# A change to a kernel

A Trainium2 kernel in raw Bass. Each change is traced through the code before it is run; then its result is given, and at the end why.

## The inputs

From the reference program:

~~~python
D_MODEL = 1024
BATCH = 1
SEQ = 256
DEPTH = 2
MEM_LEN = 256
A_HEADS = 4
A_HEAD_DIM = 64
A_WIDTH = A_HEADS * A_HEAD_DIM
CHUNK = 128
MLA_HEADS = 8
MLA_NOPE = 64
MLA_ROPE = 32
MLA_V = 64
Q_LORA = 256
KV_LORA = 128
MLA_WIDTH = MLA_HEADS * MLA_V
Q_BLOCK = 128
ROPE_BASE = 10000.0
C_WIDTH = 256
CONV_W = 3
D_WIDTH = 256
POOL_WINDOWS = (2, 4, 8, 16)
D_GROUP = D_WIDTH // len(POOL_WINDOWS)
MIX_WIDTH = A_WIDTH + MLA_WIDTH + C_WIDTH + D_WIDTH
P_A = 2 * A_WIDTH
P_B = Q_LORA + KV_LORA + MLA_ROPE
P_C = 3 * C_WIDTH
P_D = D_WIDTH
P_IN = P_A + P_B + P_C + P_D
X_HEADS = 4
X_HEAD_DIM = D_MODEL // X_HEADS
N_EXPERTS = 16
N_GROUPS = 4
EXPERTS_PER_GROUP = N_EXPERTS // N_GROUPS
TOP_K = 2
D_FF_EXPERT = 256
ALPHA = (2 * DEPTH) ** 0.25
BETA = (8 * DEPTH) ** -0.25
EPS = 1e-6
kernel_name = "hybrid_headgroup_deepnorm_moe_trunk"
~~~

The reference program's inputs, by name, type and shape:

~~~text
x: float32 [1, 256, 1024]
mem: float32 [1, 256, 1024]
positions: int32 [1, 256]
w_in: float32 [2, 1024, 1952]
gmlp_v_norm_g: float32 [2, 256]
gmlp_w_s: float32 [2, 4, 128, 128]
gmlp_b_s: float32 [2, 4, 128]
mla_q_norm_g: float32 [2, 256]
mla_w_uq: float32 [2, 256, 768]
mla_kv_norm_g: float32 [2, 128]
mla_w_ukv: float32 [2, 128, 1024]
conv_w: float32 [2, 3, 256]
pool_w: float32 [2, 4, 64, 64]
pool_scale: float32 [2, 256]
w_out: float32 [2, 1280, 1024]
ln1_g: float32 [2, 1024]
ln1_b: float32 [2, 1024]
xattn_wq: float32 [2, 1024, 1024]
xattn_wk: float32 [2, 1024, 1024]
xattn_wv: float32 [2, 1024, 1024]
xattn_wo: float32 [2, 1024, 1024]
ln2_g: float32 [2, 1024]
ln2_b: float32 [2, 1024]
router_w: float32 [1024, 16]
router_b: float32 [16]
moe_w_gate: float32 [2, 16, 1024, 256]
moe_w_up: float32 [2, 16, 1024, 256]
moe_w_down: float32 [2, 16, 256, 1024]
ln3_g: float32 [2, 1024]
ln3_b: float32 [2, 1024]
~~~

## The kernel

This version passes the check below. Parts that the changes do not touch are left out, as marked.

~~~python
from contextlib import ExitStack
import numpy as np
import concourse.bass as bass
from concourse import mybir
F32 = mybir.dt.float32
F32R = mybir.dt.float32r
BF16 = mybir.dt.bfloat16
I32 = mybir.dt.int32
ALU = mybir.AluOpType
ACT = mybir.ActivationFunctionType
AX_X = mybir.AxisListType.X
P = 128
# ... lines 13 to 19 left out
X_HEADS = 4
N_GROUPS, PER_GROUP = 4, 4
# ... lines 22 to 32 left out
RAW_SLOTS = 6
# ... lines 34 to 45 left out
def ring_jobs():
    jobs = [(f"xa{i}", "dve") for i in range(4)]
    jobs += [("cq", "act"), ("ckv", "dve"), ("v", "act"), ("ssq", "dve"), ("ssk", "dve"), ("u", "act"),
             ("rb0", "dve"), ("b", "act")]
    jobs += [("qn0", "act"), ("qn1", "act"), ("qr", "dve"), ("qrs", "dve"), ("kn0", "act"), ("kn1", "act"),
             ("vv0", "act"), ("vv1", "act")]
    jobs += [("s0", "act"), ("s1", "act"), ("c", "act"), ("s2", "act"), ("s3", "act"), ("wst", "act"), ("h", "act"),
             ("pt0", "act"), ("pt1", "act"), ("s4", "act"), ("s5", "act"), ("d", "act")]
    jobs += [(f"mt{i}", "dve") for i in range(4)]
    jobs += [("pv0", "dve"), ("xk0", "act"), ("mix", "dve"), ("pt2", "act"), ("pt3", "act"), ("s6", "act"),
             ("s7", "act"), ("xk1", "act"), ("pv1", "dve"), ("pt4", "act"), ("pt5", "act"), ("xk2", "act"),
             ("yd", "dve"), ("pv2", "dve"), ("pt6", "act"), ("pt7", "act"), ("pv3", "dve"), ("xk3", "act")]
# ... lines 58 to 65 stand in the diff
    return jobs
def hybrid_trunk_kernel(nc, x, mem, positions, w_in, gmlp_v_norm_g, gmlp_w_s, gmlp_b_s, mla_q_norm_g,
                        mla_w_uq, mla_kv_norm_g, mla_w_ukv, conv_w, pool_w, pool_scale, w_out, ln1_g,
                        ln1_b, xattn_wq, xattn_wk, xattn_wv, xattn_wo, ln2_g, ln2_b, router_w, router_b,
                        moe_w_gate, moe_w_up, moe_w_down, ln3_g, ln3_b, rope_freq, rope_sign, pool_inv, pair_order, out):
    _, SEQ, D = x.shape
    DEPTH = w_in.shape[0]
    E = router_w.shape[1]
    T = SEQ // P
    DC = D // P
    MIX = w_out.shape[1]
    YC = MIX // P
    FF = moe_w_gate.shape[3]
    QL = mla_w_uq.shape[1]
    ALPHA = float((2 * DEPTH) ** 0.25)
    assert T == 2 and DC == 8 and YC == 10 and FF == 256 and E == 16 and QL == 256
# ... lines 82 to 84 left out
    while MISC % 4:
        raise AssertionError(f"{MISC} ring jobs: the banks must come round with the layer")
# ... lines 87 to 94 left out
        by = JOBS[i][1]
# ... lines 96 to 99 left out
    def used(u, l):
        return l * UNITS + (u + 1 + SPLIT_SLOTS)
    def split(u, l):
        return l * UNITS + (u + 1 + RAW_SLOTS)
    with ExitStack() as ctx:
        def sb(name, shape, dt=F32):
            return ctx.enter_context(nc.sbuf_tensor(name, shape, dt))
        def sem(name):
            return ctx.enter_context(nc.semaphore(name))
# ... lines 109 to 111 left out
        X = sb("X", [P, T, D])
        x_hi = sb("x_hi", [P, DC, SEQ], F32R)
        x_lo = sb("x_lo", [P, DC, SEQ], F32R)
        mem_kT = sb("mem_kT", [P, T * D])
        y_hi = sb("y_hi", [P, YC, SEQ], F32R)
# ... lines 117 to 130 left out
        ident = sb("ident", [P, P])
# ... lines 132 to 134 left out
        order = sb("order", [P, 2, PER_GROUP, PER_GROUP])
        pinv = sb("pinv", [P, 2, PAD + 1])
        rw = sb("rw", [P, 3 * P], F32R)
        rw_hi, rw_lo = (rw[:, i * P:(i + 1) * P].rearrange("p (c e) -> p c e", c=DC) for i in range(2))
# ... lines 139 to 151 left out
        before = sb("before", [P, P])
        slots = sb("slots", [P, P], BF16)
        place = sb("place", [P, T, N_GROUPS])
# ... lines 155 to 190 left out
        kT = mem_kT[:].rearrange("p (c n) -> p c n", c=DC)
        xv = at(2048, T, D)
        qT = at(4096, DC, SEQ)
# ... lines 194 to 200 left out
        precede = at(4352, 8, PER_GROUP * PER_GROUP)
        precede2 = at(4480, 8, PER_GROUP * PER_GROUP)
        w_third = [rounded("w_third_hi", 6000, 2048), rounded("w_third_lo", 8048, 2048)]
        xn_hi = rounded("xn_hi", 0, T, DC, P)
        xn_lo = rounded("xn_lo", 2048, T, DC, P)
        s_t = at(4096, 2, FF)
        s_th = wsT[:].rearrange("p a b -> p (a b)").rearrange("p (a b) -> p a b", a=2)
        to_token = rounded("to_token", 4608, N_GROUPS, SEQ)
        ang = at(2048, 4, SEQ)
        pos_i = at(3072, SEQ)
        rwraw = at(3328, DC, E)
        ring = ctx.enter_context(nc.psum_tensor("ring", [P, 4, 512], F32))
        quad = ctx.enter_context(nc.psum_tensor("quad", [P, 4, 512], F32))
        def bank(name):
# ... lines 215 to 220 stand in the diff
        hi_done = sem("hi_done")
        split_done = sem("split_done")
        unit_used = sem("unit_used")
        misc_ready = sem("misc_ready")
        act_emptied = sem("act_emptied")
        dve_emptied = sem("dve_emptied")
        quad_free = sem("quad_free")
        quad_v = sem("quad_v")
        ident_ready = sem("ident_ready")
        sp_passed = sem("sp_passed")
        pe_passed = sem("pe_passed")
        act_passed = sem("act_passed")
# ... lines 233 to 238 stand in the diff
        ln_read = sem("ln_read")
        ln_var = sem("ln_var")
        ln_rstd = sem("ln_rstd")
        x_ready = sem("x_ready")
        ws_masked = sem("ws_masked")
# ... lines 244 to 268 left out
        slots_ready = sem("slots_ready")
        gathered = sem("gathered")
        gath_hi = sem("gath_hi")
        gath_lo = sem("gath_lo")
        slot_gated = sem("slot_gated")
        to_token_done = sem("to_token_done")
# ... lines 275 to 280 stand in the diff
        moe_tanh = sem("moe_tanh")
        h_ready = sem("h_ready")
        rope_arg = sem("rope_arg")
        rope_sined = sem("rope_sined")
        rwhi = sem("rwhi")
# ... lines 286 to 288 left out
        def gate_unit(k):
            return U_MOE + (2 * k if k < 2 else 3 * k - 2)
        def up_unit(k):
            return U_MOE + (1 if k == 0 else 3 * k)
        def down_unit(k):
            return U_MOE + 3 * k + 5 if k < E - 2 else UNITS - E + k
# ... lines 295 to 302 left out
        KV_PIECES = ((slice(0, 160), slice(0, 160)), (slice(160, 176), slice(144, 160)), (slice(176, 192), slice(128, 144)))
        def kv_views(dst):
            return (dst[:, 1 % SPLIT_SLOTS, 0:DC * KV_COLS].rearrange("p (k n) -> p k n", k=DC),
                    raw[:, 1 % RAW_SLOTS, 0:DC * 160].rearrange("p (k n) -> p k n", k=DC))
        @block.sync
        def _(sp):
            def load(u, l, src, shape, i=0):
                sp.wait_ge(split_done, split(u, l) - RAW_SLOTS + i)
                sp.sem_inc(sp_passed, 1)
                n = int(np.prod(shape))
                dst = raw[:, u % RAW_SLOTS, 0:n].rearrange("p (a b) -> p a b", a=shape[0])
                sp.dma_start(dst, src).then_inc(raw_full[u % RAW_SLOTS], 16)
            def by_columns(w, c0, n):
                return w[:, c0:c0 + n].rearrange("(p c) n -> p c n", c=DC)
            def expert(l, e, what, u, i):
                if what == "d":
                    load(u, l, moe_w_down[l, e].rearrange("(c p) n -> p c n", p=P), (2, D), i)
                else:
                    w = moe_w_gate if what == "g" else moe_w_up
                    load(u, l, w[l, e].rearrange("(p c) n -> p c n", c=DC), (DC, FF), i)
            with nc.allow_non_contiguous_dma(reason="small vectors, one element a partition"):
                sp.dma_start(pos_i.bitcast(I32), positions[0].partition_broadcast(P)).then_inc(pre_full, 16)
                sp.dma_start(freq[:, 0:1], rope_freq.rearrange("(p a) -> p a", a=1)).then_inc(pre_full, 16)
# ... lines 326 to 332 stand in the diff
                    n = 160 if name == "ckv" else 256
                    load(u, l, by_columns(w_in[l], first[name], n), (DC, n))
                for i in range(K_EARLY):
                    load(K_UNITS[i], l, by_columns(xattn_wk[l], 256 * i, 256), (DC, 256))
                for i, (c0, n) in enumerate(OUT_CHUNKS):
                    src = w_out[l, c0 * P:(c0 + n) * P, :].rearrange("(c p) n -> p c n", p=P)
                    load(U_OUT + i, l, src, (n, D))
                for i in range(K_EARLY, 4):
                    load(K_UNITS[i], l, by_columns(xattn_wk[l], 256 * i, 256), (DC, 256))
                for i in range(4):
                    load(U_V + i, l, xattn_wv[l].rearrange("(p c) n -> p c n", c=DC)[:, 2 * i:2 * i + 2, :], (2, D))
                for i in range(4):
                    load(U_Q + i, l, by_columns(xattn_wq[l], 256 * i, 256), (DC, 256))
# ... lines 346 to 348 left out
                for k in range(2):
                    expert(l, k, "g", gate_unit(k), 0)
                    expert(l, k, "u", up_unit(k), 0)
                with sp.Fori(0, STEPS) as i:
                    for k in (2, 3):
                        expert(l, i * 2 + k, "g", gate_unit(k), i * 6)
                        expert(l, i * 2 + (k - 2), "d", down_unit(k - 2), i * 6)
                        expert(l, i * 2 + k, "u", up_unit(k), i * 6)
                for k in (E - 2, E - 1):
                    expert(l, k, "d", down_unit(k), 0)
            for t in range(T):
                sp.wait_ge(x_ready, T + 3 * T * DEPTH - T + t + 1)
                sp.dma_start(out[0, t * P:(t + 1) * P, :], X[:, t, :]).then_inc(stored, 16)
            sp.wait_ge(stored, 16 * T)
        SMALL_LAYER = 16 * 17
        @block.gpsimd
        def _(pool):
            nc.gpsimd.memset(ident[:], 0.0)
# ... lines 367 to 371 left out
            nc.gpsimd.affine_select(out=ident[:], in_=ident[:], compare_op=ALU.not_equal, fill=1.0, base=0,
# ... lines 373 to 377 left out
            nc.gpsimd.iota(slots[:], pattern=[[1, P]], base=0, channel_multiplier=0,
# ... lines 379 to 404 left out
            for l in range(DEPTH):
# ... lines 406 to 429 left out
                for t in range(T):
                    nc.gpsimd.tensor_tensor(xn_lo[:, t], X[:, t, :].rearrange("p (q c) -> p c q", c=DC),
# ... lines 432 to 438 left out
        def _(act):
            def hi(u, l, n, i=0):
# ... lines 441 to 444 left out
                act.wait_ge(unit_used, used(slot_before(u), l) + (i * 6 if not isinstance(i, int) else 0))
                for a in range(2):
                    s = slice(a * n // 2, (a + 1) * n // 2)
                    nc.scalar.copy(unit_slot(u, 0, n)[:, s], raw[:, u % RAW_SLOTS, s]).then_inc(hi_done, 1)
            def hi_rotary(l):
                act.wait_ge(raw_full[1], l * (UNITS // RAW_SLOTS * 16) + 16)
                act.wait_ge(unit_used, used(1 - SPLIT_SLOTS, l))
                h, r = kv_views(w_hi)
                for d, sl in KV_PIECES:
                    nc.scalar.copy(h[:, :, d], r[:, :, sl])
                act.drain().then_inc(hi_done, 1)
                act.drain().then_inc(hi_done, 1)
            def move(name, l, dst, src, scale=1.0, unit=None):
                if unit is None:
                    act.wait_ge(misc_ready, misc_done(name, l))
                else:
                    act.wait_ge(unit_used, used(unit, l))
                nc.scalar.activation(dst, src, ACT.Copy, scale=scale).then_inc(act_emptied, 1)
            def x_high(name, l):
                for j in range(4):
                    act.wait_ge(misc_ready, misc_done(f"{name}{j}", l))
                    t, c = j // 2, 4 * (j % 2)
                    nc.scalar.copy(x_hi[:, c:c + 4, t * P:(t + 1) * P],
# ... lines 468 to 477 left out
                act.drain().then_inc(act_emptied, 1)
            def probs_t(h, l):
                if h >= 2:
                    act.wait_ge(misc_ready, misc_done(f"pv{h // 2 - 1}", l))
                move(f"pt{h}", l, probsT[:, h % 2, :], bank(f"pt{h}")[:, 0:384])
# ... lines 483 to 493 stand in the diff
            with act.Fori(0, DEPTH) as l:
                def ahead(u):
                    hi(u + SPLIT_SLOTS, l, size.get(u + SPLIT_SLOTS, NORMAL))
                hi(0, l, NORMAL)
                x_high("xa", l)
# ... lines 499 to 554 left out
                for t in range(T):
                    for a in range(2):
                        last = nc.scalar.copy(xv[:, t, 512 * a:512 * a + 512], quad[:, 2 * t + a, :])
                last.then_inc(quad_v, 1)
                for i in range(4):
                    move(f"xq{i}", l, qT[:, 2 * i:2 * i + 2, :], bank2(f"xq{i}"), scale=256.0 ** -0.5, unit=U_Q + i)
                    ahead(U_Q + i)
                for h in range(X_HEADS):
                    act.wait_ge(xmax_ready, l * X_HEADS + (h + 1))
                    for t in range(T):
                        nc.scalar.activation(xprobs[:, h, 256 * t:256 * t + 256],
# ... lines 566 to 575 stand in the diff
                act.wait_ge(y_ready, l * 11 + 11)
                for k in range(3):
                    hi(U_MOE + k, l, NORMAL)
                x_high("xc", l)
                move("rt0", l, logitsT, bank("rt0")[:, 0:SEQ])
                act.wait_ge(misc_ready, misc_done("rt1", l))
                nc.scalar.activation(rt[:, 1], bank("rt1")[:, 0:SEQ].rearrange("p (t e) -> p t e", t=T)[:, :, 0:E],
                                     ACT.Exp, scale=-1.0).then_inc(act_emptied, 1)
                for t in range(T):
                    last = nc.scalar.copy(xn_hi[:, t], X[:, t, :].rearrange("p (q c) -> p c q", c=DC))
                last.then_inc(xn_hi_done, 1)
                def tanh(dst, src, g_unit, i=0):
                    act.wait_ge(unit_used, used(g_unit, l) + i)
                    nc.scalar.activation(dst, src, ACT.Tanh, scale=0.5).then_inc(moe_tanh, 1)
                act.wait_ge(fits_ready, l + 1)
                act.sem_inc(act_passed, 1)
                with act.If(act.value_load(fits[0:1, 0:1], min_val=0, max_val=1)):
                    act.sem_inc(act_emptied, 8)
                    def gather_high(pair):
# ... lines 595 to 617 stand in the diff
                        hi(up_unit(k), l, NORMAL)
                        tanh(s_th[:, k % 2, :], ring[:, 0, 0:FF], gate_unit(k))
                        turned_high(k - 1)
                        hi(up_unit(k) + 1, l, NORMAL)
                        if k >= 5 and k % PER_GROUP == 1:
                            out_high(k // PER_GROUP - 1)
                        hi(up_unit(k) + 2, l, NORMAL)
                    turned_high(E - 1)
                    out_high(N_GROUPS - 1)
                with act.Else():
# ... lines 628 to 630 left out
                    tanh(m_th, ring[:, 0, :], gate_unit(0))
                    def step(k, i, e):
                        hi(up_unit(k), l, NORMAL, i)
                        act.wait_ge(dve_emptied, l * DVE_LAYER + e * 2 + (DVE_AHEAD + 2 * k - 1))
                        tanh(m_th, ring[:, 2 * (k % 2), :], gate_unit(k), i if isinstance(i, int) else i * 6)
                        hi(up_unit(k) + 1, l, NORMAL, i)
                        hi(up_unit(k) + 2, l, NORMAL, i)
                    step(1, 0, 0)
                    with act.Fori(0, STEPS) as i:
                        step(2, i, i * 2)
                        step(3, i, i * 2)
# ... lines 642 to 648 stand in the diff
                for a in range(2):
                    c = l * (2 * UNITS) + (2 * u + a + 1)
                    dve.wait_ge(hi_done, c + i * 12 if not isinstance(i, int) else c)
                    s = slice(a * n // 2, (a + 1) * n // 2)
                    last = nc.vector.tensor_tensor(unit_slot(u, 1, n)[:, s], raw[:, u % RAW_SLOTS, s],
                                                   unit_slot(u, 0, n)[:, s].bitcast(F32), ALU.subtract)
                last.then_inc(split_done, 1)
# ... lines 656 to 662 left out
            def x_low(name, l, n):
                for j in range(4):
                    dve.wait_ge(xhi_done, l * 16 + (4 * n + j + 1))
                    t, c = j // 2, 4 * (j % 2)
                    s = (slice(None), slice(c, c + 4), slice(t * P, (t + 1) * P))
                    nc.vector.tensor_tensor(x_lo[s], bank(f"{name}{j}").rearrange("p (a b) -> p a b", a=4),
                                            x_hi[s].bitcast(F32), ALU.subtract).then_inc(dve_emptied, 1)
            def split_y(c, n, src):
                nc.vector.tensor_copy(y_hi[:, c:c + n, :], src)
                dve.drain()
                nc.vector.tensor_tensor(y_lo[:, c:c + n, :], src, y_hi[:, c:c + n, :].bitcast(F32),
# ... lines 674 to 704 left out
            def layer_norm(n, l, done, count, meanwhile=(None, None)):
                def add(t):
                    for a in range(2):
                        s = slice(512 * a, 512 * a + 512)
# ... lines 709 to 719 left out
                def affine(t):
# ... lines 721 to 726 left out
                    dve.drain().then_inc(x_ready, 1)
# ... lines 728 to 734 left out
                dve.wait_ge(ln_full, l * 96 + 32 * (n + 1))
                affine(0)
                stats(1)
                if meanwhile[1]:
                    meanwhile[1]()
# ... lines 740 to 747 stand in the diff
            dve.drain()
            nc.vector.tensor_scalar(a0, a0, freq[:, 0:1], None, ALU.mult)
            dve.drain()
            nc.vector.tensor_scalar(a1, a0, 1.0 / TWO_PI, None, ALU.mult)
            dve.drain()
# ... lines 753 to 769 left out
            nc.vector.tensor_tensor(rw_lo, rwraw, rw_hi.bitcast(F32), ALU.subtract)
# ... lines 771 to 773 left out
            size = {1: DC * 160, U_OUT + 4: D, U_OUT + 5: D}
            with dve.Fori(0, DEPTH) as l:
                def split_pair(i):
                    dve.wait_ge(misc_ready, misc_done(f"pv{i}", l))
                    src = bank(f"pv{i}")[:, 0:SEQ]
                    nc.vector.tensor_copy(y_hi[:, 2 + i, :], src)
                    dve.drain()
                    nc.vector.tensor_tensor(y_lo[:, 2 + i, :], src, y_hi[:, 2 + i, :].bitcast(F32), ALU.subtract)
# ... lines 782 to 791 left out
                dve.wait_ge(unit_used, used(1, l))
# ... lines 793 to 900 left out
                halves = ((slice(0, 64), 0, pb_), (slice(64, P), 0, pc), (slice(0, 64), 1, pb_), (slice(64, P), 1, pc))
# ... lines 902 to 936 left out
                layer_norm(0, l, unit_used, used(U_K_LATE - 1, l), (lambda: (ahead(U_K_LATE - 1), ahead(U_K_LATE)), lambda: ahead(U_V)))
# ... lines 938 to 943 left out
                for h in range(X_HEADS):
# ... lines 945 to 947 left out
                for h in range(X_HEADS):
# ... lines 949 to 955 left out
                for h in range(X_HEADS):
                    dve.wait_ge(act_emptied, emptied(f"cpv{h}", l))
# ... lines 958 to 962 left out
                layer_norm(1, l, unit_used, used(U_O + 3, l))
# ... lines 964 to 976 left out
                def ranks(v, r, n):
                    N = PER_GROUP
# ... lines 979 to 993 left out
                grv = group_rank.rearrange("p (t g) -> p t g", t=T)
                four = [[PER_GROUP, 8], [1, PER_GROUP]]
# ... lines 996 to 1000 left out
                ranks(group_score, view(group_rank, [[N_GROUPS, T], [1, N_GROUPS]]), T)
# ... lines 1002 to 1004 left out
                nc.vector.tensor_tensor(view(weight, four), view(weight, four), view(group_rank, [[1, 8], [0, PER_GROUP]]),
# ... lines 1006 to 1012 left out
                dve.drain().then_inc(gates_ready, 1)
                dve.wait_ge(placed, l + 1)
                counts = bank("rt0")[:, 256:256 + 3 * N_GROUPS]
                nc.vector.tensor_copy(place[:].rearrange("p t g -> p (t g)"), counts[:, 0:T * N_GROUPS])
                nc.vector.tensor_reduce(grp[:, 0, 12:13], counts[:, T * N_GROUPS:], AX_X, ALU.max)
# ... lines 1018 to 1034 stand in the diff
                        dve.wait_ge(moe_tanh, l * E + (k + 1))
                        nc.vector.scalar_tensor_tensor(s_t[:, k % 2, :], s_th[:, k % 2, :], 1.0, ring[:, 0, 0:FF],
                                                       ALU.add, ALU.mult).then_inc(dve_emptied, 1)
                    def times_up(k):
                        dve.drain()
                        dve.wait_ge(unit_used, used(up_unit(k), l))
                        nc.vector.scalar_tensor_tensor(s_t[:, k % 2, :], s_t[:, k % 2, :], slot_gates[:, k:k + 1],
                                                       ring[:, 1, 0:FF], ALU.mult, ALU.mult).then_inc(dve_emptied, 1)
                    def turned_low(k):
                        dve.wait_ge(turned_hi, l * E + (k + 1))
# ... lines 1045 to 1052 stand in the diff
                        last.then_inc(out_split, 1)
                    gather_low(0)
                    dve.wait_ge(slot_gated, l + 1)
                    nc.vector.tensor_scalar(slot_gates[:], quad[:, 0, 0:E], 0.5, None, ALU.mult)
                    gated(0)
                    for k in range(1, E):
                        times_up(k - 1)
                        if k == E // 2:
                            gather_low(1)
                        lo(up_unit(k), l, NORMAL)
                        gated(k)
                        turned_low(k - 1)
# ... lines 1065 to 1072 stand in the diff
                    def hidden(par, gates_of, u, i, e):
                        t = m_t[:, par, :]
                        dve.wait_ge(moe_tanh, l * E + (e + 1))
                        nc.vector.scalar_tensor_tensor(t, m_th, 1.0, ring[:, 2 * par, :], ALU.add,
                                                       ALU.mult).then_inc(dve_emptied, 1)
                        dve.drain()
                        dve.wait_ge(unit_used, used(u, l) + i)
                        nc.vector.tensor_tensor(t, t, ring[:, 2 * par + 1, :], ALU.mult).then_inc(dve_emptied, 1)
# ... lines 1081 to 1084 left out
                        nc.vector.tensor_copy(y_hi[:, 2 * par:2 * par + 2, :], t2)
                        dve.drain()
                        nc.vector.tensor_tensor(y_lo[:, 2 * par:2 * par + 2, :], t2,
                                                y_hi[:, 2 * par:2 * par + 2, :].bitcast(F32),
# ... lines 1089 to 1101 left out
                    hidden(0, gate_rows(2), up_unit(2), 0, 2)
                    lo_step(3, 0)
                    with dve.Fori(1, STEPS) as i:
                        hidden(1, gate_rows(i * 2 + 1), up_unit(3) - 6, i * 6, i * 2 + 1)
                        lo_step(2, i)
# ... lines 1107 to 1113 stand in the diff
        @block.tensor
        def _(pe):
            mm = nc.tensor.matmul
            def free(name, l):
                i = INDEX[name]
# ... lines 1119 to 1124 left out
            def three(out, a_hi, a_lo, b_hi, b_lo, first, last):
                mm(out, a_hi, b_hi, start=first, stop=False)
                mm(out, a_hi, b_lo, start=False, stop=False)
                return mm(out, a_lo, b_hi, start=False, stop=last)
# ... lines 1129 to 1131 left out
            def rows_out(out, u, cols, l, n=256):
                h, lw = unit_views(u, DC, n)
                for k in range(DC):
                    r = three(out, cols(h[:, k, :]), cols(lw[:, k, :]), x_hi[:, k, :], x_lo[:, k, :], k == 0, k == DC - 1)
                return r
            def project(name, u, l, wait=True):
# ... lines 1138 to 1141 left out
                r.then_inc(unit_used, 1)
            def into_quad(a_hi, a_lo, c0, n, u, l, first, last, i=0, values=False):
                pe.wait_ge(split_done, split(u, l) + i)
                h, lw = unit_views(u, n, D)
                for t in range(T):
                    s = slice(t * P, (t + 1) * P)
                    for k in range(n):
                        for a in range(2):
                            r = three(quad[:, 2 * t + a, :], a_hi[:, c0 + k, s], a_lo[:, c0 + k, s],
                                      h[:, k, 512 * a:512 * a + 512], lw[:, k, 512 * a:512 * a + 512],
                                      first and k == 0, last and k == n - 1)
                    if last and t == 0 and not values:
                        r.then_inc(quad_ready, 1)
                r.then_inc(unit_used, 1)
            def transpose_x(name, l, n):
                for j in range(4):
# ... lines 1158 to 1160 left out
                    else:
                        pe.wait_ge(x_ready, l * (3 * T) + (n * T + t + 1))
                    o = free(f"{name}{j}", l)
                    for c in range(4):
                        src = (mem_in if name == "mt" else X)[:, t, :].rearrange("p (q c) -> p c q", c=DC)[:, c0 + c, :]
                        r = nc.tensor.transpose(o[:, c * P:(c + 1) * P], src, ident[:])
                    r.then_inc(misc_ready, 1)
            pe.sem_inc(unit_used, SPLIT_SLOTS)
            pe.wait_ge(ident_ready, 1)
            pe.sem_inc(misc_ready, PRO)
            def scores(h, l):
                o = free(f"s{h}", l)
                n0, r0 = 64 * (h % 2), 32 * (h % 4)
                for t in range(T):
                    q, k = slice(t * P, (t + 1) * P), slice(0, (t + 1) * P)
# ... lines 1176 to 1179 left out
            def probs_t(h, l):
                pe.wait_ge(probs_ready, l * MLA_HEADS + (h + 1))
                o = free(f"pt{h}", l)
                for j, c in enumerate((0, 128, 256)):
                    r = nc.tensor.transpose(o[:, c:c + 128], probs[:, h % 4, c:c + 128], ident[:])
                r.then_inc(misc_ready, 1)
            def attend(i, l):
                o = free(f"pv{i}", l)
                pe.wait_ge(act_emptied, emptied(f"pt{2 * i + 1}", l))
                for h in (2 * i, 2 * i + 1):
                    rows = slice(64 * (h % 2), 64 * (h % 2) + 64)
# ... lines 1191 to 1195 left out
            with pe.Fori(0, DEPTH) as l:
# ... lines 1197 to 1202 left out
                rows_out(o[:, SEQ:], 1, lambda v: v[:, KV_COLS - P:], l, n=KV_COLS).then_inc(unit_used, 1)
                pe.wait_ge(split_done, split(2, l))
                o = free("v", l)
                h, lw = unit_views(2, DC, 256)
                for t in range(T):
                    s = slice(t * P, (t + 1) * P)
                    for k in range(DC):
                        r = three(o[:, t * 256:(t + 1) * 256], x_hi[:, k, s], x_lo[:, k, s], h[:, k, :], lw[:, k, :],
                                  k == 0, k == DC - 1)
                r.then_inc(unit_used, 1)
# ... lines 1213 to 1223 left out
                for j in range(4):
                    r = mm(o[:, j * P:(j + 1) * P], rs[:, j:j + 1].to_broadcast([P, P]), ident[:], start=True, stop=True)
# ... lines 1226 to 1260 left out
                for h in range(A_HEADS):
                    r = nc.tensor.transpose(o[:, h * CHUNK:(h + 1) * CHUNK], ws[:, h, :], ident[:])
# ... lines 1263 to 1293 left out
                pe.sem_inc(pe_passed, 1)
                for g in range(4):
                    rows = slice(64 * (g % 2), 64 * (g % 2) + 64)
# ... lines 1297 to 1299 left out
                def out_unit(i, need):
                    c0, n = OUT_CHUNKS[i]
                    pe.wait_ge(y_ready, l * 11 + need)
                    into_quad(y_hi, y_lo, c0, n, U_OUT + i, l, i == 0, i == len(OUT_CHUNKS) - 1)
# ... lines 1304 to 1322 left out
                for h in range(X_HEADS):
                    o = free(f"cs{h}", l)
                    pe.wait_ge(act_emptied, emptied(f"xq{h}", l))
                    for t in range(T):
                        for c in range(2):
# ... lines 1328 to 1334 stand in the diff
                        for t in range(T):
                            c = 256 * m + 128 * t
# ... lines 1337 to 1342 stand in the diff
                        for m in range(2):
                            r = mm(o[:, c * SEQ:(c + 1) * SEQ], xv[:, m, 256 * h + 128 * c:256 * h + 128 * c + P],
                                   xprobsT[:, h % 2, 256 * m:256 * m + 256], start=m == 0, stop=m == 1)
                    r.then_inc(misc_ready, 1)
                for i in range(4):
                    pe.wait_ge(y_ready, l * 11 + (8 + i))
                    into_quad(y_hi, y_lo, 2 * i, 2, U_O + i, l, i == 0, i == 3)
# ... lines 1350 to 1352 left out
                for k in range(DC):
                    r = three(o[:, 0:SEQ], rw[:, k * E:k * E + P], rw[:, P + k * E:2 * P + k * E], x_hi[:, k, :],
                              x_lo[:, k, :], k == 0, k == DC - 1)
# ... lines 1356 to 1358 left out
                for t in range(T):
                    r = nc.tensor.transpose(o[:, t * P:(t + 1) * P], logitsT[:, t * P:(t + 1) * P], ident[:])
                r.then_inc(misc_ready, 1)
                pe.wait_ge(member_ready, l + 1)
                counts = bank("rt0")[:, 256:256 + 3 * N_GROUPS]
# ... lines 1364 to 1370 left out
                pe.wait_ge(fits_ready, l + 1)
                pe.sem_inc(pe_passed, 1)
                with pe.If(pe.value_load(fits[0:1, 0:1], min_val=0, max_val=1)):
                    pe.sem_inc(misc_ready, 8)
                    def gather(pair):
# ... lines 1376 to 1385 stand in the diff
                                    last = mm(o, xn_lo[:, t, 2 * r + c, :], sl, start=False, stop=t == T - 1)
                            last.then_inc(gathered, 1)
                    def project_slots(b, u, g):
                        pe.wait_ge(split_done, split(u, l))
                        h, lw = unit_views(u, DC, FF)
                        s = slice(P * (g % 2), P * (g % 2) + P)
                        for c in range(DC):
                            r = three(ring[:, b, 0:FF], x_hi[:, c, s], x_lo[:, c, s], h[:, c, :], lw[:, c, :],
                                      c == 0, c == DC - 1)
                        r.then_inc(unit_used, 1)
                    def turn(k):
                        pe.wait_ge(dve_emptied, l * DVE_LAYER + (DVE_AHEAD + 2 * (k + 1)))
                        for c in range(2):
                            r = nc.tensor.transpose(ring[:, 1, FF + c * P:FF + (c + 1) * P],
                                                    s_t[:, k % 2, c * P:(c + 1) * P], ident[:])
                        r.then_inc(turned, 1)
                    def down(k):
                        pe.wait_ge(split_done, split(down_unit(k), l))
                        pe.wait_ge(h_ready, l * E + (k + 1))
# ... lines 1405 to 1416 stand in the diff
                        for t in range(T):
                            for a in range(2):
                                for i, y in enumerate((y_hi, y_lo)):
                                    r = mm(quad[:, 2 * t + a, :], to_token[:, g, t * P:(t + 1) * P],
                                           y[:, 2 + 2 * a:4 + 2 * a, :].rearrange("p a b -> p (a b)"),
                                           start=g == 0 and i == 0, stop=g == N_GROUPS - 1 and i == 1)
# ... lines 1423 to 1428 stand in the diff
                    pe.wait_ge(gates_ready, l + 1)
                    pe.wait_ge(quad_free, l * (3 * T) + 2 * T)
                    for g in range(N_GROUPS):
                        for t in range(T):
# ... lines 1433 to 1444 stand in the diff
                            gather(1)
                            pe.wait_ge(gath_lo, l * 8 + 8)
                        elif k:
                            pe.wait_ge(dve_emptied, l * DVE_LAYER + (DVE_AHEAD + 2 * k - 1))
# ... lines 1449 to 1454 stand in the diff
                            scatter(k // PER_GROUP - 1)
                        if k >= 2:
                            down(k - 2)
                        if k:
                            pe.wait_ge(h_ready, l * E + k)
                        project_slots(1, up_unit(k), k // PER_GROUP)
# ... lines 1461 to 1463 left out
                    scatter(N_GROUPS - 1).then_inc(moe_done, 1)
                with pe.Else():
                    pe.wait_ge(gates_ready, l + 1)
                    for i in range(8):
                        o = free(f"gb{i}", l)
                        for j in range(2):
                            for t in range(T):
                                r = mm(o[:, j * SEQ + t * P:j * SEQ + (t + 1) * P],
                                       gates[:, t, 2 * i + j:2 * i + j + 1].to_broadcast([P, P]), ident[:],
                                       start=True, stop=True)
                        r.then_inc(misc_ready, 1)
                    def moe_in(b, u, i):
                        pe.wait_ge(split_done, split(u, l) + i)
                        for c in range(2):
                            r = rows_out(ring[:, b, c * SEQ:(c + 1) * SEQ], u, lambda v: v[:, c * P:(c + 1) * P], l)
                        r.then_inc(unit_used, 1)
                    def moe_down(par, u, i, e, first=False, last=False):
                        pe.wait_ge(h_ready, l * E + (e + 1))
                        into_quad(y_hi, y_lo, 2 * par, 2, u, l, first, last, i)
                    pe.wait_ge(act_emptied, emptied("gb7", l))
                    for k in range(2):
                        moe_in(2 * k, gate_unit(k), 0)
                        moe_in(2 * k + 1, up_unit(k), 0)
                    pe.wait_ge(quad_free, l * (3 * T) + 2 * T)
                    def step(k, i, e, first=False):
                        pe.wait_ge(dve_emptied, l * DVE_LAYER + e * 2 + (DVE_AHEAD + 2 * k - 2))
                        moe_in(2 * (k % 2), gate_unit(k), i)
                        moe_down(k % 2, down_unit(k - 2), i, e + (k - 2), first=first)
# ... lines 1492 to 1495 left out
                        step(2, i * 6, i * 2)
                        step(3, i * 6, i * 2)
                    moe_down(0, down_unit(E - 2), 0, E - 2)
                    moe_down(1, down_unit(E - 1), 0, E - 1, last=True)
                    pe.sem_inc(gathered, 8)
# ... lines 1501 to 1506 stand in the diff
        'xattn_wk', 'xattn_wv', 'xattn_wo', 'ln2_g', 'ln2_b', 'router_w', 'router_b', 'moe_w_gate', 'moe_w_up',
        'moe_w_down', 'ln3_g', 'ln3_b']
def shape_constants():
    half = ROPE // 2
    row = np.arange(P)
# ... lines 1512 to 1514 left out
    for g, w in enumerate(POOL_WINDOWS):
        rows = slice(64 * (g % 2), 64 * (g % 2) + 64)
        inv[rows, g // 2, 0] = 1.0 / w
        inv[rows, g // 2, 1:] = w / np.minimum(np.arange(1, PAD + 1), w)
    n = np.arange(PER_GROUP)
# ... lines 1520 to 1536 left out
~~~

## The check

Each version is built for the chip and then run in the instruction-level simulator with its race detector on. The run must end, and the outputs must be finite and agree with the reference within bounds. A version can fail by a data race, a semaphore race, a deadlock, NaN or inf, wrong values, a read of memory that it has not written, or a refusal by the build. The simulator fills memory that was never written with NaN and refuses most reads of bytes that still belong to an earlier tile.

## Change 1, to the kernel above

~~~diff
--- before.py
+++ after.py
@@ -58,8 +58,9 @@
     jobs += [(f"xb{i}", "dve") for i in range(4)]
     jobs += [(f"xq{i}", "act") for i in range(4)]
     jobs += [(f"cs{i}", "act") for i in range(4)]
+    jobs += [("cpt0", "act")]
     for i in range(4):
-        jobs += [(f"cpt{i}", "act"), (f"cpv{i}", "act")]
+        jobs += ([(f"cpt{i + 1}", "act")] if i < 3 else []) + [(f"cpv{i}", "act")]
     jobs += [(f"xc{i}", "dve") for i in range(4)]
     jobs += [("rt0", "act"), ("rt1", "act")]
     jobs += [(f"gb{i}", "act") for i in range(8)]
@@ -215,6 +216,8 @@
             return ring[:, INDEX[name] % 4, :]
         def to_slot(t):
             return (y_hi, y_lo)[t][:, 8:10, :].rearrange("p a b -> p (a b)")
+        def gather_bank(pair, r):
+            return ring[:, r % (2 if pair else 4), :]
         def bank2(name):
             return bank(name).rearrange("p (a b) -> p a b", a=2)
         raw_full = [sem(f"raw_full{i}") for i in range(RAW_SLOTS)]
@@ -233,6 +236,7 @@
         xhi_done = sem("xhi_done")
         start_full = sem("start_full")
         pre_full = sem("pre_full")
+        rw_full = sem("rw_full")
         const_full = sem("const_full")
         small_full = sem("small_full")
         ln_full = sem("ln_full")
@@ -275,6 +279,7 @@
         to_token_moved = sem("to_token_moved")
         turned = sem("turned")
         turned_hi = sem("turned_hi")
+        half_out = sem("half_out")
         out_hi = sem("out_hi")
         out_split = sem("out_split")
         moe_done = sem("moe_done")
@@ -326,7 +331,7 @@
                 sp.dma_start(freq[:, 1:2], rope_sign.rearrange("(p a) -> p a", a=1)).then_inc(pre_full, 16)
             for t in range(T):
                 sp.dma_start(X[:, t, :], x[0, t * P:(t + 1) * P, :]).then_inc(start_full, 16)
-            sp.dma_start(rwraw, router_w.rearrange("(p c) e -> p c e", c=DC)).then_inc(pre_full, 16)
+            sp.dma_start(rwraw, router_w.rearrange("(p c) e -> p c e", c=DC)).then_inc(rw_full, 16)
             with sp.Fori(0, DEPTH) as l:
                 first = {"u": 0, "v": 256, "cq": 512, "ckv": 768, "b": 928, "c": 1184, "h": 1440, "d": 1696}
                 for u, name in enumerate(IN_UNITS):
@@ -483,11 +488,13 @@
             def gelu_t(n, l):
                 act.wait_ge(gelu_arg, l * 2 + (n + 1))
                 nc.scalar.activation(th, gt, ACT.Tanh, scale=GELU_SCALE).then_inc(gelu_tanh, 1)
+            act.wait_ge(start_full, 16 * T)
+            act.sem_inc(x_ready, T)
             act.wait_ge(rope_arg, 1)
             nc.scalar.activation(rope_cos[:], ang[:, 2, :], ACT.Sin)
             nc.scalar.activation(rope_sin[:], ang[:, 3, :], ACT.Sin)
             act.drain().then_inc(rope_sined, 1)
-            act.wait_ge(pre_full, 16 * 4)
+            act.wait_ge(rw_full, 16)
             nc.scalar.copy(rw_hi, rwraw).then_inc(rwhi, 1)
             NORMAL = 2048
             size = {1: DC * 160, U_OUT + 4: D, U_OUT + 5: D}
@@ -566,10 +573,14 @@
                                              bank(f"cs{h}")[:, 256 * t:256 * t + 256], ACT.Exp,
                                              bias=smax[:, h, t:t + 1], accum_out=ssum[:, h, t:t + 1])
                     act.drain().then_inc(act_emptied, 1)
-                for h in range(X_HEADS):
+                def x_probs_t(h):
                     if h >= 2:
                         act.wait_ge(misc_ready, misc_done(f"cpv{h - 2}", l))
                     move(f"cpt{h}", l, xprobsT[:, h % 2, :], bank(f"cpt{h}"))
+                x_probs_t(0)
+                for h in range(X_HEADS):
+                    if h + 1 < X_HEADS:
+                        x_probs_t(h + 1)
                     move(f"cpv{h}", l, qT[:, 2 * h:2 * h + 2, :], bank2(f"cpv{h}"))
                 ahead(U_O)
                 ahead(U_O + 1)
@@ -595,23 +606,24 @@
                         for r in range(4):
                             act.wait_ge(gathered, l * 8 + (4 * pair + r + 1))
                             nc.scalar.copy(x_hi[:, 2 * r:2 * r + 2, :],
-                                           ring[:, r % 2, :].rearrange("p (a b) -> p a b", a=2)).then_inc(gath_hi, 1)
+                                           gather_bank(pair, r).rearrange("p (a b) -> p a b", a=2)).then_inc(gath_hi, 1)
                     def turned_high(k):
                         act.wait_ge(turned, l * E + (k + 1))
                         nc.scalar.copy(y_hi[:, k % 2, :], ring[:, 1, FF:2 * FF]).then_inc(turned_hi, 1)
                     def out_high(g):
-                        act.wait_ge(unit_used, used(down_unit(PER_GROUP * g + PER_GROUP - 1), l))
+                        act.wait_ge(half_out, l * N_GROUPS + (g + 1))
                         for a in range(2):
-                            last = nc.scalar.copy(y_hi[:, 2 + 2 * a:4 + 2 * a, :],
-                                                  ring[:, 2 + a, :].rearrange("p (a b) -> p a b", a=2))
-                        last.then_inc(out_hi, 1)
+                            if a:
+                                act.wait_ge(unit_used, used(down_unit(PER_GROUP * g + PER_GROUP - 1), l))
+                            nc.scalar.copy(y_hi[:, 2 + 2 * a:4 + 2 * a, :],
+                                           ring[:, 2 + a, :].rearrange("p (a b) -> p a b", a=2)).then_inc(out_hi, 1)
                     gather_high(0)
+                    tanh(s_th[:, 0, :], ring[:, 0, 0:FF], gate_unit(0))
                     act.wait_ge(to_token_done, l + 1)
                     for a in range(2):
                         last = nc.scalar.copy(to_token[:, 2 * a:2 * a + 2, :],
                                               ring[:, 2 + a, :].rearrange("p (a b) -> p a b", a=2))
                     last.then_inc(to_token_moved, 1)
-                    tanh(s_th[:, 0, :], ring[:, 0, 0:FF], gate_unit(0))
                     for k in range(1, E):
                         if k == E // 2:
                             gather_high(1)
@@ -642,7 +654,7 @@
                     act.sem_inc(gath_hi, 8)
                     act.sem_inc(to_token_moved, 1)
                     act.sem_inc(turned_hi, E)
-                    act.sem_inc(out_hi, N_GROUPS)
+                    act.sem_inc(out_hi, 2 * N_GROUPS)
         @block.vector
         def _(dve):
             def lo(u, l, n, i=0):
@@ -740,8 +752,6 @@
                 affine(1)
             dve.sem_inc(split_done, RAW_SLOTS)
             dve.sem_inc(dve_emptied, PRO)
-            dve.wait_ge(start_full, 32)
-            dve.sem_inc(x_ready, T)
             dve.wait_ge(pre_full, 16 * 3)
             a0, a1, a2, a3 = (ang[:, i, :] for i in range(4))
             nc.vector.tensor_copy(a0, pos_i.bitcast(I32))
@@ -1018,17 +1028,17 @@
                 dve.drain()
                 nc.vector.tensor_scalar(fits[:], grp[:, 0, 12:13], float(P), None, ALU.is_le)
                 dve.drain().then_inc(fits_ready, 1)
+                for g in range(N_GROUPS):
+                    for t in range(T):
+                        nc.vector.tensor_scalar(to_slot(t)[:, g * P:(g + 1) * P], slots[:], place[:, t, g:g + 1],
+                                                grv[:, t, g:g + 1], ALU.is_equal, ALU.mult)
+                dve.drain().then_inc(slots_ready, 1)
                 with dve.If(dve.value_load(fits[0:1, 0:1], min_val=0, max_val=1)):
-                    for g in range(N_GROUPS):
-                        for t in range(T):
-                            nc.vector.tensor_scalar(to_slot(t)[:, g * P:(g + 1) * P], slots[:], place[:, t, g:g + 1],
-                                                    grv[:, t, g:g + 1], ALU.is_equal, ALU.mult)
-                    dve.drain().then_inc(slots_ready, 1)
                     def gather_low(pair):
                         for r in range(4):
                             dve.wait_ge(gath_hi, l * 8 + (4 * pair + r + 1))
                             nc.vector.tensor_tensor(x_lo[:, 2 * r:2 * r + 2, :],
-                                                    ring[:, r % 2, :].rearrange("p (a b) -> p a b", a=2),
+                                                    gather_bank(pair, r).rearrange("p (a b) -> p a b", a=2),
                                                     x_hi[:, 2 * r:2 * r + 2, :].bitcast(F32),
                                                     ALU.subtract).then_inc(gath_lo, 1)
                     def gated(k):
@@ -1045,8 +1055,8 @@
                         nc.vector.tensor_tensor(y_lo[:, k % 2, :], ring[:, 1, FF:2 * FF], y_hi[:, k % 2, :].bitcast(F32),
                                                 ALU.subtract).then_inc(h_ready, 1)
                     def out_low(g):
-                        dve.wait_ge(out_hi, l * N_GROUPS + (g + 1))
                         for a in range(2):
+                            dve.wait_ge(out_hi, l * 2 * N_GROUPS + (2 * g + a + 1))
                             last = nc.vector.tensor_tensor(y_lo[:, 2 + 2 * a:4 + 2 * a, :],
                                                            ring[:, 2 + a, :].rearrange("p (a b) -> p a b", a=2),
                                                            y_hi[:, 2 + 2 * a:4 + 2 * a, :].bitcast(F32), ALU.subtract)
@@ -1065,8 +1075,9 @@
                         lo(up_unit(k) + 1, l, NORMAL)
                         if k >= 5 and k % PER_GROUP == 1:
                             out_low(k // PER_GROUP - 1)
+                        if k == E - 1:
+                            times_up(k)
                         lo(up_unit(k) + 2, l, NORMAL)
-                    times_up(E - 1)
                     turned_low(E - 1)
                     out_low(N_GROUPS - 1)
                 with dve.Else():
@@ -1107,7 +1118,6 @@
                         hidden(0, gate_rows(i * 2 + 2), up_unit(2), i * 6, i * 2 + 2)
                         lo_step(3, i)
                     hidden(1, gate_rows(E - 1), up_unit(E - 1), 0, E - 1)
-                    dve.sem_inc(slots_ready, 1)
                     dve.sem_inc(gath_lo, 8)
                     dve.sem_inc(out_split, N_GROUPS)
                 layer_norm(2, l, moe_done, l + 1)
@@ -1328,7 +1338,7 @@
                             r = mm(o[:, t * 256:(t + 1) * 256], qT[:, 2 * h + c, t * P:(t + 1) * P], kT[:, 2 * h + c, :],
                                    start=c == 0, stop=c == 1)
                     r.then_inc(misc_ready, 1)
-                for h in range(X_HEADS):
+                def x_probs_t(h):
                     pe.wait_ge(xprobs_ready, l * X_HEADS + (h + 1))
                     o = free(f"cpt{h}", l)
                     for m in range(2):
@@ -1337,6 +1347,10 @@
                             r = nc.tensor.transpose(o[:, c:c + P], xprobs[:, h, 256 * t + 128 * m:256 * t + 128 * m + P],
                                                     ident[:])
                     r.then_inc(misc_ready, 1)
+                x_probs_t(0)
+                for h in range(X_HEADS):
+                    if h + 1 < X_HEADS:
+                        x_probs_t(h + 1)
                     o = free(f"cpv{h}", l)
                     pe.wait_ge(act_emptied, emptied(f"cpt{h}", l))
                     for c in range(2):
@@ -1376,10 +1390,10 @@
                         for r in range(4):
                             if r < 2 and pair:
                                 pe.wait_ge(dve_emptied, l * DVE_LAYER + (DVE_AHEAD + E - 1 + r))
-                            elif r >= 2:
+                            elif pair:
                                 pe.wait_ge(gath_lo, l * 8 + (4 * pair + r - 1))
                             for c in range(2):
-                                o = ring[:, r % 2, c * 2 * P:(c + 1) * 2 * P]
+                                o = gather_bank(pair, r)[:, c * 2 * P:(c + 1) * 2 * P]
                                 for t in range(T):
                                     sl = (y_hi, y_lo)[t][:, 8 + pair, :]
                                     mm(o, xn_hi[:, t, 2 * r + c, :], sl, start=t == 0, stop=False)
@@ -1405,12 +1419,14 @@
                         if k % PER_GROUP == 0 and k:
                             pe.wait_ge(out_split, l * N_GROUPS + k // PER_GROUP)
                         h, lw = unit_views(down_unit(k), 2, D)
-                        for c in range(2):
-                            s = slice(c * P, (c + 1) * P)
-                            for a in range(2):
+                        for a in range(2):
+                            for c in range(2):
+                                s = slice(c * P, (c + 1) * P)
                                 r = three(ring[:, 2 + a, :], y_hi[:, k % 2, s], y_lo[:, k % 2, s],
                                           h[:, c, 512 * a:512 * a + 512], lw[:, c, 512 * a:512 * a + 512],
                                           k % PER_GROUP == 0 and c == 0, k % PER_GROUP == PER_GROUP - 1 and c == 1)
+                            if k % PER_GROUP == PER_GROUP - 1 and a == 0:
+                                r.then_inc(half_out, 1)
                         r.then_inc(unit_used, 1)
                     def scatter(g):
                         pe.wait_ge(out_split, l * N_GROUPS + (g + 1))
@@ -1423,6 +1439,13 @@
                             if g == N_GROUPS - 1 and t == 0:
                                 r.then_inc(quad_ready, 1) if a == 1 else None
                         return r
+                    def to_token_turns():
+                        for g in range(N_GROUPS):
+                            for t in range(T):
+                                c = (g % 2) * SEQ + t * P
+                                r = nc.tensor.transpose(ring[:, 2 + g // 2, c:c + P],
+                                                        to_slot(t)[:, g * P:(g + 1) * P].bitcast(F32), ident[:])
+                        r.then_inc(to_token_done, 1)
                     pe.wait_ge(slots_ready, l + 1)
                     pe.wait_ge(xn_lo_done, l + 1)
                     gather(0)
@@ -1433,12 +1456,6 @@
                             r = mm(quad[:, 0, 4 * g:4 * g + 4], to_slot(t)[:, g * P:(g + 1) * P].bitcast(F32),
                                    gates[:, t, 4 * g:4 * g + 4], start=t == 0, stop=t == T - 1)
                     r.then_inc(slot_gated, 1)
-                    for g in range(N_GROUPS):
-                        for t in range(T):
-                            c = (g % 2) * SEQ + t * P
-                            r = nc.tensor.transpose(ring[:, 2 + g // 2, c:c + P],
-                                                    to_slot(t)[:, g * P:(g + 1) * P].bitcast(F32), ident[:])
-                    r.then_inc(to_token_done, 1)
                     pe.wait_ge(gath_lo, l * 8 + 4)
                     for k in range(E):
                         if k == E // 2:
@@ -1449,6 +1466,8 @@
                         project_slots(0, gate_unit(k), k // PER_GROUP)
                         if k:
                             turn(k - 1)
+                        else:
+                            to_token_turns()
                         if k == 2:
                             pe.wait_ge(to_token_moved, l + 1)
                         if k >= 6 and k % PER_GROUP == 2:
@@ -1501,6 +1520,7 @@
                     pe.sem_inc(slot_gated, 1)
                     pe.sem_inc(to_token_done, 1)
                     pe.sem_inc(turned, E)
+                    pe.sem_inc(half_out, N_GROUPS)
                     pe.drain().then_inc(moe_done, 1)
 _INS = ['x', 'mem', 'positions', 'w_in', 'gmlp_v_norm_g', 'gmlp_w_s', 'gmlp_b_s', 'mla_q_norm_g', 'mla_w_uq',
         'mla_kv_norm_g', 'mla_w_ukv', 'conv_w', 'pool_w', 'pool_scale', 'w_out', 'ln1_g', 'ln1_b', 'xattn_wq',
~~~

### Trace

1. Hunks in order.
 - Ring job order becomes cpt0, cpt1, cpv0, cpt2, cpv1, cpt3, cpv2, cpv3.
 - `gather_bank(pair, r)`: four ring banks for pair 0, two for pair 1.
 - New semaphores `rw_full` and `half_out`; the rwraw DMA increments `rw_full`.
 - ACT takes over the `start_full` wait and the `x_ready` increment by T, and waits `rw_full` 16.
 - ACT cross attention: `x_probs_t(h+1)` ahead of the cpv move.
 - ACT MoE: gather banks, `out_high` in halves with one `out_hi` each, tanh 0 ahead of the to_token copy, Else increment 8.
 - DVE: start wait removed; to_slot built before the If; gather banks; `out_low` per half; `times_up(E-1)` earlier; Else `slots_ready` removed.
 - PE: cpt order, gather waits, `down` loops swapped, to_token transposes moved into k=0, Else `half_out` increment.

2. Job order. PE now issues cpt0; then (cpt1, cpv0), (cpt2, cpv1), (cpt3, cpv2), cpv3. The list gives the same order, and ACT moves in it too, so the cumulative `misc_ready` and `act_emptied` counts stay aligned. The total is still eight jobs, so MISC % 4 holds. With cpt0 at index n, the job four earlier is: cpt2 (n+3) cs3, cpv1 (n+4) cpt0, cpt3 (n+5) cpt1, cpv2 (n+6) cpv0, cpv3 (n+7) cpt2. ACT empties each of these without needing the later job, so no cycle forms.

3. Can `xprobsT[:, 0]` be overwritten by cpt2 while cpv0 reads it? ACT's `x_probs_t(2)` first waits `misc_done("cpv0")`, which the last cpv0 matmul increments. PE issues cpv0 before cpt2 and cpv0 needs only `emptied("cpt0")`. cpt3 against cpv1 is the same. Both accesses are ordered.

4. rwraw. `pre_full` now totals 48 and DVE waits 48; ACT waits `rw_full` 16 before `nc.scalar.copy(rw_hi, rwraw)`. DVE's `rw_lo` reads rw_hi, hence must follow `rwhi`; its wait line is left out. Any unseen wait on `pre_full` 64 would hang, but none is printed other than the one replaced.

5. `x_ready` now has two incrementers. ACT waits `start_full` 32, then adds 2. PE waits 1 and 2 for the xa transposes in layer 0. Could DVE's increment meet those waits? DVE's first one ends `affine` in layer_norm 0, which needs products of the xa transposes, so it follows PE's wait; the total stays 2 + 6 per layer. Does DVE now read X without a wait of its own on the DMA? Its X read in `add` follows `x_low` waiting `xhi_done`, which ACT raises after its own `start_full` wait. The order holds transitively. SP issues the X loads before its loop with no wait, so ACT cannot hang there.

6. gather(0) in banks 2 and 3 without waits. Who used them last? The gb jobs are the final eight and MISC is a multiple of 4, so rt0 has index MISC-10, bank 2, and rt1 MISC-9, bank 3. Bank 2 holds logits, read by ACT's `move("rt0")` before PE can transpose logitsT for rt1, and the counts, read by DVE's `tensor_copy` and `tensor_reduce` before `fits_ready`. Bank 3 is read by ACT's Exp into `rt[:, 1]`. DVE ranks and gates come from that value; the wait itself is in left-out lines, but the Exp increments `act_emptied` and DVE's data needs it. PE then waits `fits_ready` and `slots_ready`. Banks 0 and 1 held xc2 and xc3, emptied before rt0's matmuls could use x_lo. No bank is overwritten early.

7. Pair 0 readers: `gather_high` and `gather_low` both use bank r. PE waits `gath_lo` l*8+4 before k=0, so all four banks have been read by DVE, and by ACT before it through `gath_hi`. Only then do the gate 0 projection (bank 0) and `to_token_turns` (banks 2, 3) write. Pair 1: r=0 and 1 wait AHEAD+15 (gated 7) and AHEAD+16 (times_up 7); r=2 and 3 wait `gath_lo` 8l+5 and 8l+6. Banks 0 and 1 are free each time.

8. tanh 0 before the to_token copy: could ACT and PE wait on each other? PE at k=0 does the gate 0 projection with no need of to_token; ACT's tanh waits that; PE goes on to the transposes; ACT then waits `to_token_done`. At k=2 PE waits `to_token_moved`, ahead of down(0) writing banks 2 and 3. ACT reads bank 0 while PE writes 2 and 3. The Trainium skill (PSUM) says that engines collide only in one bank and quadrant, so this is clean.

9. to_slot before the If. Writers: DVE into chunks 8:10 of y_hi and y_lo. The last PE readers of those chunks were the out projection, which DVE waited for before layer_norm 0. The cross-attention outputs use chunks 0 to 7, and the Else path 0 to 3. `place` is followed by drains before use. `slots_ready` gets one increment per layer on both paths, so removing the Else increment keeps l+1 exact. The later transposes read chunks 8:10 while experts write 0:2 and 2:6, no overlap.

10. Halved output. In `down`, for k%4 == 3, the a=0 chain of both c ends first and increments `half_out`; a=1 then ends with `unit_used`. Each bank's start is at c=0 of k%4 == 0 and its stop at c=1 of k%4 == 3, so the sums are unchanged. ACT copies bank 2 while PE writes bank 3: different banks. ACT reads bank 3 only after `unit_used`; DVE reads bank 2 after `out_hi` 2g+1 and bank 3 after 2g+2. Do y_hi[2:6] still feed scatter(g-1)? scatter(g-1) is at k=4g+2 and down(4g+3) at k=4g+5; the Trainium skill (TensorE) says matmuls start and complete in program order, so `half_out` implies it is done. down(4) at k=6 follows out_split 1. For g=3, layer 0: half_out 4, out_hi 7 and 8; layer 1 starts from 4 and 8. Else adds 4 and 8, matching.

11. `times_up(15)` ahead of the last lo. At k=15 DVE has done lo(U+45), gated, turned_low(14), lo(U+46). times_up waits the up 15 projection, U+45. PE needs split of U+43, U+44, U+45, and h_ready 15 from turned_low(14); U+47 is down(15), not needed. No hang. `dve_emptied` order is still gated 15, times_up 15, so turn(15) waits +32 properly.

12. Weighing: counts, banks and buffers close in every place. The riskiest new access is gather(0) into bank 3 while ACT might still read rt1; DVE's dependency on that Exp before `slots_ready`, and PE's `pe.wait_ge(slots_ready, l + 1)`, order it. The remaining doubt is unseen waits on moved semaphores. The forecast is a pass.

Verdict before the run: it passes the check (chance of passing: 88 in 100).

### Result

The version passed the check.

## Why change 1 passed

A near version failed with a semaphore race:

~~~text
SemaphoreRace: DVE (I-1698) waits for semaphore $120 pre_full >= 48, which can be met by SP (I-57) (incremented it to 16), SP (I-58) (incremented it to 32), SP (I-59) (incremented it to 48) and also by SP (I-58) (incremented it to 32), SP (I-59) (incremented it to 48), SP (I-62) (incremented it to 64): on hardware the wait may pass after either.
~~~

From that version to this one:

~~~diff
--- before.py
+++ after.py
@@ -237,4 +237,5 @@
         start_full = sem("start_full")
         pre_full = sem("pre_full")
+        rw_full = sem("rw_full")
         const_full = sem("const_full")
         small_full = sem("small_full")
@@ -331,5 +332,5 @@
             for t in range(T):
                 sp.dma_start(X[:, t, :], x[0, t * P:(t + 1) * P, :]).then_inc(start_full, 16)
-            sp.dma_start(rwraw, router_w.rearrange("(p c) e -> p c e", c=DC)).then_inc(pre_full, 16)
+            sp.dma_start(rwraw, router_w.rearrange("(p c) e -> p c e", c=DC)).then_inc(rw_full, 16)
             with sp.Fori(0, DEPTH) as l:
                 first = {"u": 0, "v": 256, "cq": 512, "ckv": 768, "b": 928, "c": 1184, "h": 1440, "d": 1696}
@@ -494,5 +495,5 @@
             nc.scalar.activation(rope_sin[:], ang[:, 3, :], ACT.Sin)
             act.drain().then_inc(rope_sined, 1)
-            act.wait_ge(pre_full, 16 * 4)
+            act.wait_ge(rw_full, 16)
             nc.scalar.copy(rw_hi, rwraw).then_inc(rwhi, 1)
             NORMAL = 2048
~~~

The change most easily broke at `dve.wait_ge(pre_full, 16 * 3)`. The deciding rule comes from the message: a wait is refused when different sets of increments can meet it.

In the near version the router load also incremented `pre_full`, for a total of 64, while DVE waited for 48. The message names I-57, I-58, I-59, and also I-58, I-59, I-62. I-62 brings the count to 64, so it is the `rwraw` load, the last of the four that the code issues on `pre_full`. The second set leaves out I-57, the first of them, which loads `pos_i`, so that load may still be in flight when DVE reads `pos_i`.

Here that load does `.then_inc(rw_full, 16)` and ACT waits `act.wait_ge(rw_full, 16)`. `pre_full` then ends at 48, so the wait needs all three loads.

The kernel before the change had the same shared counter, but DVE first ran `dve.wait_ge(start_full, 32)`, on loads issued between I-59 and the router load. That wait, now ACT's, likely satisfied the checker. The Trainium skill (DMA) says that completion is not FIFO per issuing engine, but also that each SDMA engine's increment lands only after that engine's earlier writes. A chip was not run.

The trace in hindsight. Step 4 decided it: "`pre_full` now totals 48 and DVE waits 48". It recounted the total but did not ask what a shared counter would allow, or connect the split with DVE's removed `start_full` wait, so the real risk was closed without being named.

The recounted values hold: banks 2 and 3 for `rt0` and `rt1`, +15 and +16 in `dve_emptied`, `out_hi` 7 and 8, and +32 for `turn(15)`.

Steps 4 and 6 rested partly on left-out lines: DVE's `rwhi` wait and its wait for the Exp. The pass settles these in the simulator, along with step 4's doubt about an unseen wait on 64.

To carry over. When a change moves a wait off an engine, recheck the later waits there on semaphores shared by several DMAs: a threshold below the total can be met by different sets of loads, so give a load that the wait does not count its own semaphore, unless its increment is ordered after the wait or after the increments that the wait counts.
